# A change to a kernel

A Trainium2 kernel in raw Bass. Each change is traced through the code before it is run; then its result is given, and at the end why.

## The inputs

From the reference program:

~~~python
D_MODEL = 1024
BATCH = 1
SEQ = 256
DEPTH = 4
N_MIXERS = 3
FOX_HEADS = 16
FOX_HEAD_DIM = D_MODEL // FOX_HEADS
Q_BLOCK = 128
S5_GROUP = 16
S5_GROUPS = D_MODEL // S5_GROUP
S5_STATE = 64
SCAN_CHUNK = 128
POOL_WINDOWS = (2, 4, 8, 16)
POOL_GROUP = D_MODEL // len(POOL_WINDOWS)
D_FF = ((8 * D_MODEL + 3 * 256 - 1) // (3 * 256)) * 256
DN_ALPHA = (2.0 * DEPTH) ** 0.25
DN_BETA = (8.0 * DEPTH) ** -0.25
LN_EPS = 1e-5
N_FOX = (DEPTH + 2) // 3
N_S5 = (DEPTH + 1) // 3
N_POOL = DEPTH // 3
kernel_name = "fox_s5_pool_interleaved_deepnorm"
_drawn_inputs = setup_inputs
def setup_inputs(seed: int = 0) -> dict:
    key = jax.random.key(seed)
    ks = jax.random.split(key, 32)
    f32 = jnp.float32
    def nrm(k, shape, sc):
        return jax.random.normal(k, shape, f32) * sc
    d = D_MODEL
    a_im_base = math.pi * jnp.arange(S5_STATE, dtype=f32)
    return {
        "x": nrm(ks[0], (BATCH, SEQ, d), 1.0),
        "ln_g": 1.0 + nrm(ks[1], (DEPTH, 2, d), 0.02),
        "ln_b": nrm(ks[2], (DEPTH, 2, d), 0.02),
        "fox_w_qkv": nrm(ks[3], (N_FOX, d, 3 * d), d ** -0.5),
        "fox_w_f": nrm(ks[4], (N_FOX, d, FOX_HEADS), 0.1 * d ** -0.5),
        "fox_b_f": jax.random.uniform(ks[5], (N_FOX, FOX_HEADS), f32, 1.0, 6.0),
        "fox_w_o": nrm(ks[6], (N_FOX, d, d), DN_BETA * d ** -0.5),
        "s5_w_in": nrm(ks[7], (N_S5, d, d), d ** -0.5),
        "s5_a_re": -0.5 + nrm(ks[8], (N_S5, S5_GROUPS, S5_STATE), 0.01),
        "s5_a_im": a_im_base + nrm(ks[9], (N_S5, S5_GROUPS, S5_STATE), 0.01),
        "s5_log_dt": jax.random.uniform(ks[10], (N_S5, S5_GROUPS), f32, math.log(1e-3), math.log(1e-1)),
        "s5_b_re": nrm(ks[11], (N_S5, S5_GROUPS, S5_STATE, S5_GROUP), (2 * S5_GROUP) ** -0.5),
        "s5_b_im": nrm(ks[12], (N_S5, S5_GROUPS, S5_STATE, S5_GROUP), (2 * S5_GROUP) ** -0.5),
        "s5_c_re": nrm(ks[13], (N_S5, S5_GROUPS, S5_GROUP, S5_STATE), S5_STATE ** -0.5),
        "s5_c_im": nrm(ks[14], (N_S5, S5_GROUPS, S5_GROUP, S5_STATE), S5_STATE ** -0.5),
        "s5_d": nrm(ks[15], (N_S5, d), 1.0),
        "s5_w_glu": nrm(ks[16], (N_S5, d, 2 * d), DN_BETA * d ** -0.5),
        "s5_b_glu": nrm(ks[17], (N_S5, 2 * d), 0.02),
        "pool_w_in": nrm(ks[18], (N_POOL, d, d), d ** -0.5),
        "pool_w_grp": nrm(ks[19], (N_POOL, len(POOL_WINDOWS), POOL_GROUP, POOL_GROUP), POOL_GROUP ** -0.5),
        "pool_scale": 1.0 + nrm(ks[20], (N_POOL, d), 0.02),
        "pool_w_out": nrm(ks[21], (N_POOL, d, d), DN_BETA * d ** -0.5),
        "ffn_w1": nrm(ks[22], (DEPTH, d, D_FF), d ** -0.5),
        "ffn_w3": nrm(ks[23], (DEPTH, d, D_FF), d ** -0.5),
        "ffn_w2": nrm(ks[24], (DEPTH, D_FF, d), DN_BETA * D_FF ** -0.5),
    }
def setup_inputs(seed=0):
    import zlib
    import numpy as np
    out = dict(_drawn_inputs(seed))
    spreads = {}
    factors = {'fox_w_f': 37.087,
     's5_a_re': 64.0,
     's5_a_im': 64.0,
     's5_log_dt': 64.0,
     's5_b_re': 64.0,
     's5_b_im': 64.0,
     's5_c_re': 64.0,
     's5_c_im': 64.0,
     's5_b_glu': 28.294,
     'pool_scale': 76.324}
    for name, (base, spread) in spreads.items():
        noise = np.random.default_rng([zlib.crc32(name.encode()), seed]).standard_normal(out[name].shape)
        drawn = base * np.exp(spread * noise) if base else spread * noise
        out[name] = __import__('jax').numpy.asarray(drawn.astype(out[name].dtype))
    for name, factor in factors.items():
        out[name] = (out[name] * factor).astype(out[name].dtype)
    return out
~~~

## The kernel

This version passes the check below. Parts that the changes do not touch are left out, as marked.

~~~python
from contextlib import ExitStack
import numpy as np
import concourse.bass as bass
from concourse import mybir
F32 = mybir.dt.float32
F32R = mybir.dt.float32r
I32 = mybir.dt.int32
ALU = mybir.AluOpType
ACT = mybir.ActivationFunctionType
AX_X = mybir.AxisListType.X
P = 128
SEQ = 256
D = 1024
KC = D // P
TM = SEQ // P
HALF = 512
DEPTH = 4
D_FF = 2816
FCH = D_FF // P
HEADS, HD = 16, 64
PAIRS = HEADS // 2
GROUPS, GC, ST = 64, 16, 64
STEP = P // GC
NBLK = SEQ // STEP
WINDOWS = (2, 4, 8, 16)
ALPHA = (2.0 * DEPTH) ** 0.25
LN_EPS = 1e-5
NEG = -1.0e30
RAW = 6
SPL = 3
T_FOX = KC + 2 * PAIRS + KC
T_S5 = KC + 2 * KC
T_POOL = KC + 2 + KC
T_FFN = 3 * FCH
MIXERS = ("fox", "s5", "pool", "fox")
MIX_TILES = {"fox": T_FOX, "s5": T_S5, "pool": T_POOL}
C_ID = 0
C_PERM = C_ID + P
C_MASK = C_PERM + P
C_HOT = C_MASK + 2 * P
C_SGN = C_HOT + HEADS
C_NSGN = C_SGN + 1
C_EPS = C_NSGN + 1
C_ID16 = C_EPS + 1
C_INV = C_ID16 + GC
C_N = C_INV + 4 * 16
EXP_C = [1 / 5040, 1 / 720, 1 / 120, 1 / 24, 1 / 6, 0.5]
LN2_HI, LN2_LO = 0.693145751953125, 1.42860677e-06
TWO_PI = (6.28125, 0.0019350051879882812, 3.019916e-07)
MAGIC = 12582912.0
# ... lines 51 to 65 left out
def build(nc, t, layers=DEPTH, last_ffn=True):
# ... lines 67 to 73 left out
    with ExitStack() as ctx:
        def sb(name, shape, dt=F32):
            return ctx.enter_context(nc.sbuf_tensor(name, shape, dt))
        def sem(name):
            return ctx.enter_context(nc.semaphore(name))
        bank = [ctx.enter_context(nc.psum_tensor(f"bank{i}", [P, HALF], F32)) for i in range(8)]
# ... lines 80 to 96 left out
        slot = [sb(f"slot{i}", [P, 2 * D]) for i in range(5)]
# ... lines 98 to 103 left out
        pscale = sb("pscale", [P, KC])
        mag8 = sb("mag8", [P, GROUPS])
        turn = sb("turn", [P, GROUPS])
        def overlay(*specs):
            with ExitStack() as inner:
                return [inner.enter_context(nc.sbuf_tensor(n, s, d)) for n, s, d in specs]
        KQ = HD + HEADS
        ohi, olo = overlay(("ohi", [P, KC, SEQ], F32R), ("olo", [P, KC, SEQ], F32R))
        cosT, sinT = overlay(("cosT", [P, GROUPS, NBLK], F32), ("sinT", [P, GROUPS, NBLK], F32))
        sb("held", [P, 2 * KC * SEQ])
        qa, ka, vt, sc, pT, zg, ones = overlay(
            ("qa", [KQ, HEADS, SEQ], F32), ("ka", [KQ, HEADS, SEQ], F32), ("vt", [P, TM, D], F32),
            ("sc", [P, 2, 3 * P], F32), ("pT", [P, 2, 3 * P], F32), ("zg", [HEADS, 4, SEQ], F32), ("ones", [HEADS, SEQ], F32))
        BT = sb("BT", [P, GROUPS, P])
        CT = sb("CT", [P, GROUPS, STEP, GC])
        ones_row = CT[0:1, 0, :, :].rearrange("p d c -> p (d c)")
        bglu = BT[0:1, 0:16, :].rearrange("p g n -> p (g n)")
        res = slot[0][:, :].rearrange("p (m d) -> p m d", m=TM)
# ... lines 122 to 135 left out
        h_ready, hhi_ready, hlo_ready = sem("h_ready"), sem("hhi_ready"), sem("hlo_ready")
        dve_own, act_own, pool_own = sem("dve_own"), sem("act_own"), sem("pool_own")
        stored = sem("stored")
        gate_ps, gate_z, gate_l, ka_rows, qa_rows = sem("gate_ps"), sem("gate_z"), sem("gate_l"), sem("ka_rows"), sem("qa_rows")
        v_sb, q_sb, k_sb = sem("v_sb"), sem("q_sb"), sem("k_sb")
        s_ps, s_sb, e_sb, p_sb = sem("s_ps"), sem("s_sb"), sem("e_sb"), sem("p_sb")
        pT_ps, pT_sb, o_ps, ohi_sb, olo_sb = sem("pT_ps"), sem("pT_sb"), sem("o_ps"), sem("ohi_sb"), sem("olo_sb")
        prm_act, prm_dve = sem("prm_act"), sem("prm_dve")
        lam_ready = sem("lam_ready")
        wb_ps, bt_sb, bt_sb2, m_ps, m_sb, m_sb2, m_d, m_st, zero_st, tables = (
            sem(n) for n in ("wb_ps", "bt_sb", "bt_sb2", "m_ps", "m_sb", "m_sb2", "m_d", "m_st", "zero_st", "tables"))
        ug_sb = sem("ug_sb")
        tp_ld = [sem(f"tp_ld{j}") for j in range(4)]
        u_sb, u2_ld, uT_ps, uT_sb = sem("u_sb"), sem("u2_ld"), sem("uT_ps"), sem("uT_sb")
        st_ps, st_sb, sw_ps, rot_sb, g_sb, gw_ps, hs_sb = (sem(n) for n in ("st_ps", "st_sb", "sw_ps", "rot_sb", "g_sb", "gw_ps", "hs_sb"))
        y_ps, y_sb, yt_ld, yT_ps, yhi_sb, ylo_sb = (sem(n) for n in ("y_ps", "y_sb", "yt_ld", "yT_ps", "yhi_sb", "ylo_sb"))
        glu_ps, sig_sb = sem("glu_ps"), sem("sig_sb")
        pads_zero = sem("pads_zero")
        pu_sb, pm_sb, phi_sb, plo_sb = sem("pu_sb"), sem("pm_sb"), sem("phi_sb"), sem("plo_sb")
        pg_ps, zhi_sb, zlo_sb = sem("pg_ps"), sem("zhi_sb"), sem("zlo_sb")
        ident = cst[:, C_ID:C_ID + P]
        sgn = cst[:, C_SGN:C_SGN + 1]
        nsgn = cst[:, C_NSGN:C_NSGN + 1]
        def g3(s, a=0, n=GROUPS, w=NBLK):
            return slot[s][:, a:a + n * w].rearrange("p (g n) -> p g n", g=n)
        u_tm = slot[0][:, :].rearrange("p (m d) -> p m d", m=TM)
        U2 = slot[4][:, :].rearrange("p (s c) -> p s c", s=STEP)
        Msb = slot[2][:, :].rearrange("p (g n) -> p g n", g=16)
        U2s = slot[4][:, :].rearrange("p (s g c) -> p g s c", s=STEP, g=16)
        Ug = slot[0][:, :].rearrange("p (g s c) -> p g s c", g=16, s=STEP)
        Ust, Ssb, rot = g3(2), g3(3), g3(4)
        BA, BB = (slot[1][:, i * D:(i + 1) * D].rearrange("p (g c) -> p g c", g=GROUPS) for i in range(2))
        CA, CB = (slot[3][:, i * D:(i + 1) * D].rearrange("p (g c) -> p g c", g=GROUPS) for i in range(2))
        y_tm = slot[4][:, :].rearrange("p (m d) -> p m d", m=TM)
        PADT = 16
        ub = [slot[1][:, i * 272:(i + 1) * 272] for i in range(6)]
        FIRST = [(cst[:, :], t["consts"]), (ln_col[:, :, :, :], t["ln_col"]), (wf[:, :, :, :], t["wf"]), (bf[:, :], t["bf"]),
                 (prm[:, :, :], t["s5_prm"])]
        LATER = [(dcol[:, :], t["s5_dcol"]), (slot[1][:, :], t["s5_B"]), (slot[3][:, :], t["s5_C"]),
                 (pscale[:, :], t["pool_scale"])]
        ctx.enter_context(nc.allow_low_precision(reason="float32r halves of float32 values"))
        block = ctx.enter_context(nc.Block())
        @block.sync
        def _(sp):
            sp.dma_start(x_tm[:, :, :], t["x"].rearrange("(m p) d -> p m d", m=TM)).then_inc(x_landed, 16)
            for dst, src in FIRST:
                sp.dma_start(dst, src).then_inc(small_landed, 16)
            for c in range(RAW):
                sp.dma_start(raw[:, c, :], t["w"][c]).then_inc(raw_landed[c], 16)
            for dst, src in LATER:
                sp.dma_start(dst, src).then_inc(later_landed, 16)
            rounds = n_tiles // RAW
            with sp.Fori(1, rounds) as i:
                for c in range(RAW):
                    sp.wait_ge(w_lo, RAW * i + (c + 1 - RAW))
                    sp.dma_start(raw[:, c, :], t["w"][RAW * i + c]).then_inc(raw_landed[c], 16)
            for c in range(n_tiles - rounds * RAW):
                sp.wait_ge(w_lo, RAW * (rounds - 1) + c + 1)
                sp.dma_start(raw[:, c, :], t["w"][RAW * rounds + c]).then_inc(raw_landed[c], 16)
        @block.gpsimd
        def _(pool):
# ... lines 197 to 204 left out
            def step(ins):
                own[0] += 1
                ins.then_inc(pool_own, 1)
                pool.wait_ge(pool_own, own[0])
            TT = nc.gpsimd.tensor_tensor
            TS = nc.gpsimd.tensor_scalar
            def cmul(yr, yi, ar, ai, br, bi, t1, t2):
                step(TT(t1, ar, br, ALU.mult))
                step(TT(t2, ai, bi, ALU.mult))
                step(TT(yr, t1, t2, ALU.subtract))
                step(TT(t1, ar, bi, ALU.mult))
                step(TT(t2, ai, br, ALU.mult))
                step(TT(yi, t1, t2, ALU.add))
            def s5_parameters():
                G = GROUPS
                def r(i, n=1):
                    return slot[0][:, i * G:(i + n) * G]
# ... lines 222 to 230 left out
                for k in (1, 2, 4):
                    bc = lambda v: v[:, k - 1:k, :].to_broadcast([P, k, G])
                    cmul(pr[:, k:2 * k, :], pi[:, k:2 * k, :], pr[:, 0:k, :], pi[:, 0:k, :], bc(pr), bc(pi), ta[:, 0:k, :], tb[:, 0:k, :])
                zr, zi = r(0), r(1)
                step(TS(r(5), pr[:, 0, :], -1.0, None, ALU.add))
                step(TT(r(3), r(5), ar, ALU.mult))
                step(TT(r(4), pi[:, 0, :], ai, ALU.mult))
                step(TT(r(3), r(3), r(4), ALU.add))
                step(TT(zr, r(3), den, ALU.mult))
                step(TT(r(3), pi[:, 0, :], ar, ALU.mult))
# ... lines 241 to 243 left out
                step(TS(zi, r(3), sgn, None, ALU.mult))
                wide = lambda v: v.unsqueeze(2).to_broadcast([P, G, GC])
                wA = slot[4][:, 0:D].rearrange("p (g c) -> p g c", g=G)
                wB = slot[4][:, D:2 * D].rearrange("p (g c) -> p g c", g=G)
# ... lines 248 to 251 left out
                step(TT(BA, BA, wide(zr), ALU.mult))
                step(TT(BA, BA, wA, ALU.add))
                step(TT(BB, BB, wide(zr), ALU.mult))
                step(TT(BB, BB, wB, ALU.subtract))
# ... lines 256 to 262 left out
                step(TT(r(4), r(3), r(3), ALU.mult))
                step(TT(mag8[:, :], r(4), r(4), ALU.mult))
                nc.gpsimd.memset(slot[4][:, 0:1], 0.0).then_inc(lam_ready, 1)
            def s5_tables():
# ... lines 267 to 273 left out
                for i in range(GROUPS // nb):
                    gs = slice(i * nb, (i + 1) * nb)
                    pw = lambda v, k: v[:, gs, :].unsqueeze(3).to_broadcast([P, nb, k, GC])
                    cw = lambda v, k: v[:, gs, :].unsqueeze(2).to_broadcast([P, nb, k, GC])
                    step(TT(CT[:, gs, :, :], pw(prg, STEP), cw(CA, STEP), ALU.mult))
                    step(TT(tC, pw(pig, STEP), cw(CB, STEP), ALU.mult))
                    step(TT(CT[:, gs, :, :], CT[:, gs, :, :], tC, ALU.add))
                    step(TT(BTs[:, gs, 0:7, :], pw(prb, 7), cw(BA, 7), ALU.mult))
                    step(TT(tW, pw(pib, 7), cw(BB, 7), ALU.mult))
                    step(TT(BTs[:, gs, 0:7, :], BTs[:, gs, 0:7, :], tW, ALU.add))
                    nc.gpsimd.tensor_copy(BTs[:, gs, 7, :], BA[:, gs, :])
                def r(i):
                    return slot[4][:, D // 2 + i * GROUPS:D // 2 + (i + 1) * GROUPS]
# ... lines 287 to 302 left out
            for l in range(layers):
# ... lines 304 to 313 left out
                for k in range(2):
# ... lines 315 to 325 left out
                    for m in range(TM):
                        pool.wait_ge(xn_ready[m], n + 1)
                        step(TT(x_tm[:, m, :], res[:, m, :], gb[:, 0, :], ALU.mult))
                        TT(x_tm[:, m, :], x_tm[:, m, :], gb[:, 1, :], ALU.add).then_inc(x_ready, 1)
                    n += 1
        @block.scalar
        def _(act):
            nxt = [0]
            own = [0]
            def step(ins):
                own[0] += 1
                ins.then_inc(act_own, 1)
                act.wait_ge(act_own, own[0])
            def hi(c, k=0):
                act.wait_ge(raw_landed[c % RAW], 16 * (c // RAW + 1) + 16 * k)
                if c >= SPL:
                    act.wait_ge(w_used, c - SPL + 1 + RAW * k)
                nc.scalar.activation(whi[:, c % SPL, :], raw[:, c % RAW, :], ACT.Copy).then_inc(w_hi, 1)
            def hi_to(c):
                while nxt[0] <= min(c, n_tiles - 1):
                    hi(nxt[0])
                    nxt[0] += 1
            def ln(n, ahead):
# ... lines 349 to 359 left out
                for b in range(4):
                    if b % 2:
                        act.wait_ge(xnT_ready, 4 * (n + 1) + b + 1)
                        for q in range(2):
                            cols = slice(q * SEQ, (q + 1) * SEQ)
                            k = 2 * b + q
                            if n < 0:
                                ins = nc.scalar.copy(xval[:, b, cols], bank[4 + b][:, cols])
                            else:
                                ins = nc.scalar.activation(xval[:, b, cols], bank[4 + b][:, cols], ACT.Identity,
# ... lines 370 to 376 left out
                def chunk(c, k=0, dc=0):
                    t0 = T0 + 3 * c
                    hi(t0 + 2, k)
                    act.wait_ge(w_used, t0 + (0 if c else 1) + RAW * k)
                    nc.scalar.activation(silu[:, :], bank[4][:, 0:SEQ], ACT.Silu).then_inc(silu_ready, 1)
                    hi(t0 + 3, k)
                    act.wait_ge(h_ready, E0 + c + 1 + 2 * k)
                    nc.scalar.activation(hhi[:, c % 2, :], hval[:, :], ACT.Copy).then_inc(hhi_ready, 1)
                    hi(t0 + 4, k)
# ... lines 386 to 398 left out
            def fox(l, f):
# ... lines 400 to 409 left out
                for j in range(2):
                    act.wait_ge(w_used, T0 + KC)
                    nc.scalar.copy(vt[:, 0, j * HALF:(j + 1) * HALF], bank[j][:, :]).then_inc(v_sb, 1)
                E1 = PAIRS * f
                E2 = HEADS * f
                for j in range(PAIRS + 2):
# ... lines 416 to 418 left out
                    if j < PAIRS:
                        act.wait_ge(w_used, tq + 1)
                        for s in range(2):
                            nc.scalar.copy(qa[0:HD, 2 * j + s, :], bank[4][s * HD:(s + 1) * HD, 0:SEQ]).then_inc(q_sb, 1)
                        hi_to(tq + 3)
                    if j >= 2:
                        for s in range(2):
                            act.wait_ge(pT_ps, E2 + 2 * (j - 2) + s + 1)
                            if j >= 3:
                                act.wait_ge(o_ps, E1 + j - 2)
                            nc.scalar.copy(pT[:, s, :], bank[s][:, 0:3 * P]).then_inc(pT_sb, 1)
                    if 1 <= j <= PAIRS:
                        for s in range(2):
# ... lines 432 to 436 left out
                    if j >= 2:
                        act.wait_ge(o_ps, E1 + j - 1)
                        nc.scalar.copy(ohi[:, j - 2, :], bank[2 + j % 2][:, 0:SEQ]).then_inc(ohi_sb, 1)
                for c in range(KC - 1):
                    hi_to(T0 + KC + 2 * PAIRS + c + 2)
            def s5(l):
                T0 = starts[l]
                for c in range(KC):
                    hi_to(T0 + c + 2)
                    act.wait_ge(wb_ps, 2 * c + 1)
                    nc.scalar.copy(BT[:, 8 * c:8 * c + 4, :], bank[4 + (2 * c) % 4][:, :].rearrange("p (g n) -> p g n", g=4)).then_inc(bt_sb, 1)
                act.wait_ge(x_ready, TM * 2 * l)
                act.wait_ge(w_used, T0 + KC)
                for j in range(2):
                    nc.scalar.copy(u_tm[:, 0, j * HALF:(j + 1) * HALF], bank[j][:, :]).then_inc(u_sb, 1)
                act.wait_ge(u_sb, 4)
                for j in range(4):
                    for m in range(TM):
                        act.dma_start(U2[32 * j + 16 * m:32 * j + 16 * m + 16, :, :], u_tm[:, m, 256 * j:256 * j + 256]).then_inc(u2_ld, 16)
                for b in range(2):
                    act.wait_ge(m_ps, 2 * b + 1)
                    nc.scalar.copy(Msb[:, 8 * b:8 * b + 4, :], bank[4 + 2 * b][:, :].rearrange("p (g n) -> p g n", g=4)).then_inc(m_sb, 1)
                    if b == 0:
                        act.wait_ge(u2_ld, 16 * 8)
                        nc.scalar.copy(Ug[:, 0:8, :, :], U2s[:, 0:8, :, :]).then_inc(ug_sb, 1)
                act.wait_ge(m_d, 1)
                act.wait_ge(zero_st, 16 * 8)
                toep = t["toep"].rearrange("p (g n) -> p g n", g=GROUPS)
                for s in range(STEP):
                    for j in range(4):
                        act.dma_start(toep[s * GC:(s + 1) * GC, 16 * j:16 * j + 16, s * GC:P],
                                      Msb[32 * j:32 * j + GC, :, 0:P - s * GC]).then_inc(m_st, 16)
                act.wait_ge(m_st, 16 * 32)
                for j in range(4):
                    act.wait_ge(uT_ps, j + 1)
                    nc.scalar.copy(Ust[:, 16 * j:16 * j + 16, :], bank[4 + j][:, :].rearrange("p (g n) -> p g n", g=16)).then_inc(uT_sb, 1)
                for j in range(4):
                    act.wait_ge(st_ps, j + 1)
                    act.dma_start(BT[:, 16 * j:16 * j + 16, :], t["toep"][:, j * 2 * D:(j + 1) * 2 * D].rearrange("p (g n) -> p g n", g=16)).then_inc(tp_ld[j], 16)
                    nc.scalar.copy(Ssb[:, 16 * j:16 * j + 16, :], bank[j][:, :].rearrange("p (g n) -> p g n", g=16)).then_inc(st_sb, 1)
                ys = slot[3][:, :].rearrange("p (s g c) -> p g s c", s=STEP, g=16)
                for b in range(4):
                    act.wait_ge(y_ps, b + 1)
                    nc.scalar.activation(ys[:, 4 * b:4 * b + 4, :, :], bank[b][:, :].rearrange("p (g s c) -> p g s c", g=4, s=STEP), ACT.Gelu_apprx_tanh).then_inc(y_sb, 1)
                act.dma_start(bglu, t["b_glu"]).then_inc(bglu_landed, 16)
                act.wait_ge(y_sb, 4)
                for j in range(4):
                    for m in range(TM):
                        act.dma_start(y_tm[:, m, 256 * j:256 * j + 256], slot[3][32 * j + 16 * m:32 * j + 16 * m + 16, :]).then_inc(yt_ld, 16)
                for b in range(4):
                    act.wait_ge(yT_ps, b + 1)
                    nc.scalar.copy(ohi[:, 2 * b:2 * b + 2, :], bank[4 + b][:, :].rearrange("p (k t) -> p k t", k=2)).then_inc(yhi_sb, 1)
                for j in range(2):
                    for c in range(KC):
                        hi_to(min(T0 + KC + j * KC + c + 2, T0 + T_S5))
                    for m in range(TM):
                        if m == 0:
                            act.wait_ge(glu_ps, j + 1)
                        else:
                            act.wait_ge(w_used, T0 + KC + (j + 1) * KC)
                        nc.scalar.activation(slot[1][:, (2 * j + m) * HALF:(2 * j + m + 1) * HALF], bank[4 - 4 * j + 2 * m + 1][:, :], ACT.Sigmoid).then_inc(sig_sb, 1)
            def poolmix(l):
                T0 = starts[l]
                act.wait_ge(later_landed, 16 * len(LATER))
                act.wait_ge(pads_zero, 1)
                for c in range(KC):
                    hi_to(T0 + c + 2)
                    act.wait_ge(w_used, T0 + c + 1)
                    if c >= 2:
                        act.wait_ge(pm_sb, c - 1)
                    nc.scalar.copy(ub[c % 2][:, PADT:], bank[c % 2][:, 0:SEQ]).then_inc(pu_sb, 1)
                    if c >= 1:
                        act.wait_ge(pm_sb, c)
                        nc.scalar.copy(ohi[:, c - 1, :], slot[3][:, ((c - 1) % 2) * SEQ:((c - 1) % 2 + 1) * SEQ]).then_inc(phi_sb, 1)
                act.wait_ge(pm_sb, KC)
                nc.scalar.copy(ohi[:, KC - 1, :], slot[3][:, ((KC - 1) % 2) * SEQ:((KC - 1) % 2 + 1) * SEQ]).then_inc(phi_sb, 1)
                for c in range(2):
                    hi_to(T0 + KC + c + 2)
# ... lines 515 to 546 left out
        def _(dve):
            nxt = [0]
            own = [0]
            V = nc.vector
            def step(ins):
                own[0] += 1
                ins.then_inc(dve_own, 1)
                dve.wait_ge(dve_own, own[0])
            def lo(c, k=0):
                dve.wait_ge(w_hi, c + 1 + RAW * k)
                V.tensor_tensor(wlo[:, c % SPL, :], raw[:, c % RAW, :], whi[:, c % SPL, :].bitcast(F32), ALU.subtract).then_inc(w_lo, 1)
            def lo_to(c):
                while nxt[0] <= min(c, n_tiles - 1):
                    lo(nxt[0])
                    nxt[0] += 1
            def residual(n, m, j, src):
                if n > 0 and j == 0:
                    dve.wait_ge(x_ready, TM * (n - 1) + m + 1)
                cols = slice(j * HALF, (j + 1) * HALF)
                step(V.scalar_tensor_tensor(res[:, m, cols], x_tm[:, m, cols], ALPHA, src, ALU.mult, ALU.add))
                return V.bn_stats(stats[:, m, j, :], res[:, m, cols])
            def mean_rstd(n, m):
                dve.wait_ge(std_ready, TM * n + m + 1)
                step(V.reciprocal(rstd[:, m, :], std[:, m, :]))
            def ln(n, ahead, last_tile=None, glu=None):
                if n >= 0:
# ... lines 573 to 590 left out
                    if n == n_ln - 1:
                        dve.wait_ge(gb_landed, 32 * n_ln)
                        for m in range(TM):
                            dve.wait_ge(var_ready, TM * n + m + 1)
                            step(V.scalar_tensor_tensor(x_tm[:, m, :], res[:, m, :], mv[:, m, 0:1], gb[:, 0, :], ALU.subtract, ALU.mult))
                            mean_rstd(n, m)
                            V.scalar_tensor_tensor(x_tm[:, m, :], x_tm[:, m, :], rstd[:, m, :], gb[:, 1, :], ALU.mult, ALU.add).then_inc(x_ready, 1)
                        return
                    mean_rstd(n, 1)
# ... lines 600 to 603 left out
                def x_lo(b):
                    dve.wait_ge(xval_ready[b % 2], 2 * (n + 1) + b // 2 + 1)
                    dve.wait_ge(xhi_ready, 4 * (n + 1) + b + 1)
                    V.tensor_tensor(xlo[:, 2 * b:2 * b + 2, :], xval[:, b, :].rearrange("p (k t) -> p k t", k=2),
                                    xhi[:, 2 * b:2 * b + 2, :].bitcast(F32), ALU.subtract).then_inc(xT_ready, 1)
# ... lines 609 to 625 left out
                def gate(c, k=0):
                    dve.wait_ge(silu_ready, E0 + c + 1 + 2 * k)
                    dve.wait_ge(w_used, T0 + 3 * c + (1 if c else 2) + RAW * k)
                    V.tensor_tensor(hval[:, :], bank[5][:, 0:SEQ], silu[:, :], ALU.mult).then_inc(h_ready, 1)
                def gate_lo(c, k=0):
                    dve.wait_ge(hhi_ready, E0 + c + 1 + 2 * k)
                    V.tensor_tensor(hlo[:, c % 2, :], hval[:, :], hhi[:, c % 2, :].bitcast(F32), ALU.subtract).then_inc(hlo_ready, 1)
                def chunk(c, k=0):
                    t0 = T0 + 3 * c
                    lo(t0 + 2, k)
                    gate(c, k)
                    lo(t0 + 3, k)
                    gate_lo(c, k)
                    lo(t0 + 4, k)
                    dve.wait_ge(hlo_ready, E0 + c + 1 + 2 * k)
# ... lines 641 to 649 left out
            def fox(l, f):
# ... lines 651 to 653 left out
                dve.wait_ge(gate_ps, f + 1)
                step(V.tensor_scalar(zg[:, 0, :], bank[3][0:HEADS, 0:SEQ], bf[:, f:f + 1], None, ALU.add))
                step(V.tensor_scalar(zg[:, 3, :], zg[:, 0, :], -1.0, None, ALU.mult))
                V.tensor_tensor(zg[:, 1, :], zg[:, 0, :], zg[:, 3, :], ALU.max).then_inc(gate_z, 1)
                step(V.tensor_scalar(zg[:, 3, :], zg[:, 3, :], 0.0, 8.0, ALU.max, ALU.mult))
                step(V.memset(ones[:, :], 1.0))
                dve.wait_ge(gate_l, f + 1)
                step(V.scalar_tensor_tensor(zg[:, 1, :], zg[:, 2, :], 8.0, zg[:, 3, :], ALU.mult, ALU.add))
                step(V.tensor_tensor_scan(zg[:, 0, :], ones[:, :], zg[:, 1, :], 0.0, ALU.mult, ALU.add))
                V.tensor_copy(ka[HD:KQ, :, :], zg[:, 0, :].unsqueeze(1).to_broadcast([HEADS, HEADS, SEQ])).then_inc(ka_rows, 1)
                for c in range(KC):
                    lo_to(T0 + c + 2)
# ... lines 666 to 670 left out
                for j in range(PAIRS + 2):
# ... lines 672 to 685 left out
                    if 1 <= j <= PAIRS:
                        for s in range(2):
# ... lines 688 to 690 left out
                            V.tensor_tensor_reduce(sc[:, s, 0:P], bank[6 + s][:, 0:P], cst[:, C_MASK + P:C_MASK + 2 * P], 1.0, NEG,
                                                   ALU.add, ALU.max, smx[:, s, 0:1])
                            step(V.tensor_tensor_reduce(sc[:, s, P:3 * P], bank[6 + s][:, P:3 * P], cst[:, C_MASK:C_MASK + 2 * P], 1.0, NEG,
                                                        ALU.add, ALU.max, smx[:, s, 1:2]))
                            V.tensor_scalar(smx[:, s, 2:4], smx[:, s, 0:2], -0.125, None, ALU.mult).then_inc(s_sb, 1)
                    if j >= 2:
# ... lines 697 to 700 left out
            def vexp(y, x, a, b, ci):
                step(V.tensor_scalar(a, x, 1.4426950408889634, MAGIC, ALU.mult, ALU.add))
                step(V.tensor_scalar(a, a, MAGIC, None, ALU.subtract))
                step(V.tensor_scalar(a, a, -127.0, 128.0, ALU.max, ALU.min))
                step(V.scalar_tensor_tensor(b, a, -LN2_HI, x, ALU.mult, ALU.add))
                step(V.scalar_tensor_tensor(b, a, -LN2_LO, b, ALU.mult, ALU.add))
                step(V.tensor_scalar(ci.bitcast(I32), a, 127.0, float(1 << 23), ALU.add, ALU.mult))
                step(V.tensor_scalar(y, b, EXP_C[0], None, ALU.mult))
                for cf in EXP_C[1:] + [1.0]:
                    step(V.scalar_tensor_tensor(y, y, cf, b, ALU.add, ALU.mult))
                step(V.tensor_scalar(y, y, 1.0, None, ALU.add))
                step(V.tensor_tensor(y, y, ci, ALU.mult))
            def cmul(yr, yi, ar, ai, br, bi, t1, t2):
                step(V.tensor_tensor(t1, ar, br, ALU.mult))
                step(V.tensor_tensor(t2, ai, bi, ALU.mult))
                step(V.tensor_tensor(yr, t1, t2, ALU.subtract))
                step(V.tensor_tensor(t1, ar, bi, ALU.mult))
                step(V.tensor_tensor(t2, ai, br, ALU.mult))
                step(V.tensor_tensor(yi, t1, t2, ALU.add))
            def s5_angles(part):
                def r(i, n=1):
                    return slot[0][:, i * GROUPS:(i + n) * GROUPS]
# ... lines 723 to 731 left out
                if part == 3:
                    step(V.tensor_scalar(t1, th, 1.0 / (2 * np.pi), MAGIC, ALU.mult, ALU.add))
                    step(V.tensor_scalar(t1, t1, MAGIC, None, ALU.subtract))
                    for cpart in TWO_PI:
                        step(V.scalar_tensor_tensor(th, t1, -cpart, th, ALU.mult, ALU.add))
                    step(V.tensor_scalar(r(4), th, np.pi, -np.pi, ALU.min, ALU.max))
                if part == 4:
                    step(V.tensor_scalar(t1, r(4), np.pi / 2, -2 * np.pi, ALU.is_gt, ALU.mult))
                    step(V.scalar_tensor_tensor(t2, r(4), np.pi / 2, t1, ALU.add, ALU.add))
                    step(V.tensor_scalar(r(5), t2, np.pi, -np.pi, ALU.min, ALU.max))
                if part == 5:
                    step(V.tensor_tensor(t1, ar, ar, ALU.mult))
                    step(V.tensor_tensor(t2, ai, ai, ALU.mult))
                    step(V.tensor_tensor(t1, t1, t2, ALU.add))
                    V.reciprocal(den, t1).then_inc(prm_dve, 1)
            def s5(l, n):
                T0 = starts[l]
                G = GROUPS
                for c in range(KC):
                    lo_to(T0 + c + 2)
                    dve.wait_ge(wb_ps, 2 * c + 2)
                    V.tensor_copy(BT[:, 8 * c + 4:8 * c + 8, :], bank[5 + (2 * c) % 4][:, :].rearrange("p (g n) -> p g n", g=4)).then_inc(bt_sb2, 1)
                dve.wait_ge(x_ready, TM * 2 * l)
                dve.wait_ge(w_used, T0 + KC)
                for j in range(2):
                    V.tensor_copy(u_tm[:, 1, j * HALF:(j + 1) * HALF], bank[2 + j][:, :]).then_inc(u_sb, 1)
                tD = hval[:, :].rearrange("p (g c) -> p g c", g=16)
                step(V.tensor_tensor(tD, dcol[:, :].unsqueeze(2).to_broadcast([P, 16, GC]),
                                     cst[:, C_ID16:C_ID16 + GC].unsqueeze(1).to_broadcast([P, 16, GC]), ALU.mult))
                dve.wait_ge(m_ps, 2)
                V.tensor_copy(Msb[:, 4:8, :], bank[5][:, :].rearrange("p (g n) -> p g n", g=4))
                dve.wait_ge(u2_ld, 16 * 8)
                V.tensor_copy(Ug[:, 8:16, :, :], U2s[:, 8:16, :, :]).then_inc(ug_sb, 1)
                dve.wait_ge(m_ps, 4)
                step(V.tensor_copy(Msb[:, 12:16, :], bank[7][:, :].rearrange("p (g n) -> p g n", g=4)))
                dve.wait_ge(m_sb, 2)
                V.tensor_tensor(Msb[:, :, 0:GC], Msb[:, :, 0:GC], tD, ALU.add).then_inc(m_d, 1)
                dec = g3(1)
                step(V.tensor_copy(dec, mag8[:, :].unsqueeze(2).to_broadcast([P, G, NBLK])))
                step(V.memset(dec[:, :, 0:1], 0.0))
                tmp0 = g3(0)
                for j in range(4):
                    q = slice(16 * j, 16 * j + 16)
                    dve.wait_ge(st_sb, j + 1)
                    step(V.tensor_tensor(rot[:, q, :], Ssb[:, q, :], cosT[:, q, :], ALU.mult))
                    dve.wait_ge(sw_ps, j + 1)
                    step(V.tensor_tensor(tmp0[:, q, :], bank[4 + j][:, :].rearrange("p (g n) -> p g n", g=16), sinT[:, q, :], ALU.mult))
                    step(V.tensor_tensor(rot[:, q, :], rot[:, q, :], tmp0[:, q, :], ALU.subtract))
                for j in range(4):
                    c = slice(HALF * j, HALF * (j + 1))
                    V.tensor_tensor_scan(slot[3][:, c], slot[1][:, c], slot[4][:, c], 0.0, ALU.mult, ALU.add).then_inc(g_sb, 1)
                Hs = g3(1)
                dve.wait_ge(g_sb, 4)
                step(V.memset(Hs[:, :, 0:1], 0.0))
                for j in range(4):
                    q = slice(16 * j, 16 * j + 16)
                    step(V.tensor_tensor(rot[:, q, :], Ssb[:, q, :], cosT[:, q, :], ALU.mult))
                    dve.wait_ge(gw_ps, j + 1)
                    step(V.tensor_tensor(tmp0[:, q, :], bank[4 + j][:, :].rearrange("p (g n) -> p g n", g=16), sinT[:, q, :], ALU.mult))
                    V.tensor_tensor(Hs[:, q, 1:NBLK], rot[:, q, 0:NBLK - 1], tmp0[:, q, 0:NBLK - 1], ALU.add).then_inc(hs_sb, 1)
                dve.wait_ge(y_ps, 4)
                V.memset(ones_row, 1.0).then_inc(ones_set, 1)
                for b in range(4):
                    dve.wait_ge(yhi_sb, b + 1)
                    V.tensor_tensor(olo[:, 2 * b:2 * b + 2, :], bank[4 + b][:, :].rearrange("p (k t) -> p k t", k=2),
                                    ohi[:, 2 * b:2 * b + 2, :].bitcast(F32), ALU.subtract).then_inc(ylo_sb, 1)
                def glu(m, j):
                    dve.wait_ge(sig_sb, 2 * j + m + 1)
                    q = slice((2 * j + m) * HALF, (2 * j + m + 1) * HALF)
                    step(V.tensor_tensor(slot[3][:, q], bank[4 - 4 * j + 2 * m][:, :], slot[1][:, q], ALU.mult))
                    return slot[3][:, q]
                for j in range(2):
                    for c in range(KC):
                        lo_to(min(T0 + KC + j * KC + c + 2, T0 + T_S5))
                    for m in range(TM):
                        if j == 0:
                            residual(n, m, 0, glu(m, 0))
                return glu
            def poolmix(l):
                T0 = starts[l]
                V.memset(slot[1][:, 0:6 * 272], 0.0).then_inc(pads_zero, 1)
                dve.wait_ge(pads_zero, 1)
                for c in range(KC):
# ... lines 815 to 820 left out
                    for i in range(w + 1):
                        sh = 1 << i
                        off += sh
                        d = ub[2 + i]
                        step(V.tensor_tensor(d[:, off:], s[:, off:], s[:, off - sh:272 - sh], ALU.add))
                        s = d
                    if c >= 2:
# ... lines 828 to 867 left out
        def _(pe):
            mm = nc.tensor.matmul
            def x_split(n, kc):
                if n is not None and kc % 2 == 0:
                    pe.wait_ge(xT_ready, 4 * n + kc // 2 + 1)
            def fm(c, k, dst, bhi, blo, chunks=None, w_at=None, n=None):
                chunks = list(range(KC)) if chunks is None else chunks
                w_at = (lambda i: slice(i * P, (i + 1) * P)) if w_at is None else w_at
                s = c % SPL
                for i, kc in enumerate(chunks):
                    x_split(n, kc)
                    wh, wl = whi[:, s, w_at(i)], wlo[:, s, w_at(i)]
                    mm(dst, wh, bhi[:, kc, :], start=(i == 0), stop=False)
                    mm(dst, wh, blo[:, kc, :], start=False, stop=False)
                    ins = mm(dst, wl, bhi[:, kc, :], start=False, stop=(i == len(chunks) - 1))
                return ins
            def tm(c, a_hi, a_lo, banks, first, last, done=None):
                s = c % SPL
                for m in range(TM):
                    cols = slice(m * P, (m + 1) * P)
                    for j in range(2):
                        mm(banks[2 * m + j][:, :], a_hi[:, cols], whi[:, s, j * HALF:(j + 1) * HALF], start=first, stop=False)
                    for j in range(2):
                        mm(banks[2 * m + j][:, :], a_hi[:, cols], wlo[:, s, j * HALF:(j + 1) * HALF], start=False, stop=False)
                    for j in range(2):
                        ins = mm(banks[2 * m + j][:, :], a_lo[:, cols], whi[:, s, j * HALF:(j + 1) * HALF], start=False, stop=last)
                    if done is not None:
                        done(m, ins)
                return ins
            def tm_end(acts, ready):
                ready(0)
                for i, b in ((0, 0), (0, 1), (1, 0), (1, 1), (0, 2), (1, 2), (0, 3), (1, 3)):
# ... lines 900 to 903 left out
                    cols, half = slice(m * P, (m + 1) * P), slice(b % 2 * HALF, (b % 2 + 1) * HALF)
                    mm(bank[b][:, :], a_hi[:, cols], whi[:, s, half], start=False, stop=False)
                    mm(bank[b][:, :], a_hi[:, cols], wlo[:, s, half], start=False, stop=False)
                    ins = mm(bank[b][:, :], a_lo[:, cols], whi[:, s, half], start=False, stop=(i == 1))
# ... lines 908 to 911 left out
            def used(ins):
                ins.then_inc(w_used, 1)
            def lnT(n, src):
                for m in range(TM):
                    if n >= 0:
                        pe.wait_ge(xn_ready[m], n + 1)
                    for b in range(4):
                        for q in range(2):
                            ins = nc.tensor.transpose(bank[4 + b][:, q * SEQ + m * P:q * SEQ + (m + 1) * P],
                                                      src[:, m, (2 * b + q) * P:(2 * b + q + 1) * P], ident)
                        if m == TM - 1:
                            ins.then_inc(xnT_ready, 1)
# ... lines 924 to 927 left out
                def up(c, k=0, first=False):
                    t0 = T0 + (3 * c - 1 if not first else 0)
                    pe.wait_ge(w_lo, t0 + 1 + RAW * k)
                    if E0 + c >= 1:
                        pe.wait_ge(silu_ready, E0 + c + 2 * k)
                    ins = fm(t0, k, bank[4][:, 0:SEQ], xhi, xlo, n=n if first else None)
                    used(ins)
                    pe.wait_ge(w_lo, t0 + 2 + RAW * k)
                    if E0 + c >= 1:
                        pe.wait_ge(h_ready, E0 + c + 2 * k)
                    ins = fm(t0 + 1, k, bank[5][:, 0:SEQ], xhi, xlo)
                    used(ins)
                def down(c, k=0, first=False):
                    t = T0 + 3 * c + 4
                    pe.wait_ge(w_lo, t + 1 + RAW * k)
                    pe.wait_ge(hlo_ready, E0 + c + 1 + 2 * k)
                    ins = tm(t, hhi[:, c % 2, :], hlo[:, c % 2, :], acc, first, False)
                    used(ins)
# ... lines 946 to 957 left out
                def ready(i):
                    pe.wait_ge(w_lo, t + i + 1)
                    pe.wait_ge(hlo_ready, E0 + h + i + 1)
                tm_end([(t + i, hhi[:, (h + i) % 2, :], hlo[:, (h + i) % 2, :]) for i in range(2)], ready)
            def fox(l, f, n):
# ... lines 963 to 973 left out
                    def logits_read(m, ins):
                        if m == 0:
                            pe.wait_ge(gate_z, f + 1)
                    used(tm(T0 + c, xhi[:, c, :], xlo[:, c, :], bank[0:4], c == 0, c == KC - 1, logits_read if c == 0 else None))
                for j in range(PAIRS + 2):
# ... lines 979 to 1000 left out
                    if 1 <= j <= PAIRS:
# ... lines 1002 to 1006 left out
                        for s in range(2):
                            h = 2 * (j - 1) + s
                            if j >= 2:
                                pe.wait_ge(s_sb, E2 + 2 * (j - 2) + s + 1)
                            mm(bank[6 + s][:, 0:P], qa[:, h, 0:P], ka[:, h, 0:P], start=True, stop=True)
                            mm(bank[6 + s][:, P:3 * P], qa[:, h, P:SEQ], ka[:, h, :], start=True, stop=True).then_inc(s_ps, 1)
                    if j >= 2:
                        o = bank[2 + j % 2]
                        if j >= 4:
                            pe.wait_ge(olo_sb, E1 + j - 3)
                        for s in range(2):
                            h = 2 * (j - 2) + s
                            pe.wait_ge(pT_sb, E2 + h + 1)
                            dst = slice(s * HD, (s + 1) * HD)
                            mm(o[dst, 0:SEQ], vt[:, 0, h * HD:(h + 1) * HD], pT[:, s, 0:SEQ], start=True, stop=False)
                            ins = mm(o[dst, P:SEQ], vt[:, 1, h * HD:(h + 1) * HD], pT[:, s, SEQ:3 * P], start=False, stop=True)
                        ins.then_inc(o_ps, 1)
                T1 = T0 + KC + 2 * PAIRS
# ... lines 1025 to 1030 left out
            def s5(l, n):
# ... lines 1032 to 1047 left out
                for b in range(4):
                    for q in range(4):
                        for j in range(4):
                            g = 16 * j + 4 * b + q
                            lhs = slot[1][:, g * GC:g * GC + 32]
                            mm(bank[4 + b][32 * j:32 * j + 32, q * P:q * P + GC], lhs, CA[:, g, :], start=True, stop=True)
                            ins = mm(bank[4 + b][32 * j:32 * j + 32, q * P + GC:(q + 1) * P], lhs,
                                     CT[:, g, 0:STEP - 1, :].rearrange("p d c -> p (d c)"), start=True, stop=True)
                    ins.then_inc(m_ps, 1)
                pe.wait_ge(ug_sb, 2)
                pe.wait_ge(m_d, 1)
                for j in range(4):
                    for g in range(16):
                        ins = nc.tensor.transpose(bank[4 + j][:, g * NBLK:(g + 1) * NBLK], slot[0][32 * j:32 * j + 32, g * P:(g + 1) * P],
                                                  cst[32 * j:32 * j + 32, C_ID + 32 * j:C_ID + 32 * j + 32])
                    ins.then_inc(uT_ps, 1)
                for j in range(4):
                    pe.wait_ge(uT_sb, j + 1)
                    for g in range(16):
                        ins = mm(bank[j][:, g * NBLK:(g + 1) * NBLK], BT[:, 16 * j + g, :], Ust[:, 16 * j + g, :], start=True, stop=True)
                    ins.then_inc(st_ps, 1)
                perm = cst[:, C_PERM:C_PERM + P]
                for j in range(4):
                    pe.wait_ge(st_sb, j + 1)
                    mm(bank[4 + j][:, :], perm, slot[3][:, j * HALF:(j + 1) * HALF], start=True, stop=True).then_inc(sw_ps, 1)
                pe.wait_ge(st_sb, 4)
                def y_at(g):
                    j, b, q = g // 16, g % 16 // 4, g % 4
                    return bank[b][32 * j:32 * j + 32, q * P:(q + 1) * P], (0, 32 * j)
                for g in range(GROUPS):
                    if g % 16 == 0:
                        pe.wait_ge(tp_ld[g // 16], 16)
                    dst, pos = y_at(g)
                    mm(dst, Ust[:, g, :], BT[:, g, :], start=(g % 4 == 0), stop=False, tile_position=pos, skip_group_check=True)
                for j in range(4):
                    pe.wait_ge(g_sb, 4)
                    mm(bank[4 + j][:, :], perm, slot[3][:, j * HALF:(j + 1) * HALF], start=True, stop=True).then_inc(gw_ps, 1)
                pe.wait_ge(hs_sb, 4)
                for b in range(4):
                    for q in range(4):
                        for j in range(4):
                            g = 16 * j + 4 * b + q
                            dst, pos = y_at(g)
                            ins = mm(dst, slot[1][:, g * NBLK:(g + 1) * NBLK], CT[:, g, :, :].rearrange("p d c -> p (d c)"),
                                     start=False, stop=True, tile_position=pos, skip_group_check=True)
                    ins.then_inc(y_ps, 1)
                def bias(j, b):
                    v = b % 2
                    mm(bank[4 - 4 * j + b][:, :], ones_row, bglu[:, v * D + j * HALF:v * D + (j + 1) * HALF], start=True, stop=False)
                pe.wait_ge(ones_set, 1)
                pe.wait_ge(bglu_landed, 16)
                for b in range(4):
                    pe.wait_ge(y_sb, b + 1)
                    bias(1, b)
                pe.wait_ge(yt_ld, 16 * 8)
                for b in range(4):
                    for q in range(2):
                        for m in range(TM):
                            ins = nc.tensor.transpose(bank[4 + b][:, q * SEQ + m * P:q * SEQ + (m + 1) * P], y_tm[:, m, (2 * b + q) * P:(2 * b + q + 1) * P], ident)
                    ins.then_inc(yT_ps, 1)
                T1 = T0 + KC
                for b in range(4):
                    pe.wait_ge(ylo_sb, b + 1)
                    bias(0, b)
                for j in range(2):
                    banks = bank[4 - 4 * j:8 - 4 * j]
                    for c in range(KC):
                        pe.wait_ge(w_lo, T1 + j * KC + c + 1)
                        def done(m, ins):
                            if m == 0:
                                ins.then_inc(glu_ps, 1)
                        ins = tm(T1 + j * KC + c, ohi[:, c, :], olo[:, c, :], banks, False, c == KC - 1, done if c == KC - 1 else None)
                        used(ins)
            def poolmix(l, n):
# ... lines 1122 to 1172 left out
    def fm(a, c):
        tiles.append(a[:, c * P:(c + 1) * P].reshape(KC, P, P).transpose(1, 0, 2).reshape(P, D))
    def tm(a, kc):
        tiles.append(a[kc * P:(kc + 1) * P, :])
# ... lines 1177 to 1212 left out
def kernel(**inputs):
# ... lines 1214 to 1216 left out
    def col(a):
        return np.ascontiguousarray(np.moveaxis(a.reshape(*a.shape[:-1], KC, P), -1, 0))
    def state_rows(top, bottom):
        return np.concatenate([top.swapaxes(0, 1), bottom.swapaxes(0, 1)], 0)
    are, aim, ldt = w["s5_a_re"][0], w["s5_a_im"][0], w["s5_log_dt"][0]
# ... lines 1222 to 1243 left out
    for name, a in arrays.items():
        a = np.ascontiguousarray(a)
        in_map[f"in_{name}"] = a
        t[name] = nc.dram_tensor(f"in_{name}", a.shape, mybir.dt.from_np(a.dtype), kind="ExternalInput").ap()
    t["toep"] = nc.dram_tensor("toep", (P, GROUPS * P), F32, kind="Internal").ap()
    t["out"] = nc.dram_tensor("out", (SEQ, D), F32, kind="ExternalOutput").ap()
# ... lines 1250 to 1253 left out
~~~

## The check

Each version is built for the chip and then run in the instruction-level simulator with its race detector on. The run must end, and the outputs must be finite and agree with the reference within bounds. A version can fail by a data race, a semaphore race, a deadlock, NaN or inf, wrong values, a read of memory that it has not written, or a refusal by the build. The simulator fills memory that was never written with NaN and refuses most reads of bytes that still belong to an earlier tile.

## Change 1, to the kernel above

~~~diff
--- before.py
+++ after.py
@@ -163,7 +163,7 @@
         Msb = slot[2][:, :].rearrange("p (g n) -> p g n", g=16)
         U2s = slot[4][:, :].rearrange("p (s g c) -> p g s c", s=STEP, g=16)
         Ug = slot[0][:, :].rearrange("p (g s c) -> p g s c", g=16, s=STEP)
-        Ust, Ssb, rot = g3(2), g3(3), g3(4)
+        Ust, Ssb, rot = g3(1), g3(3), g3(4)
         BA, BB = (slot[1][:, i * D:(i + 1) * D].rearrange("p (g c) -> p g c", g=GROUPS) for i in range(2))
         CA, CB = (slot[3][:, i * D:(i + 1) * D].rearrange("p (g c) -> p g c", g=GROUPS) for i in range(2))
         y_tm = slot[4][:, :].rearrange("p (m d) -> p m d", m=TM)
@@ -466,7 +466,6 @@
                     for j in range(4):
                         act.dma_start(toep[s * GC:(s + 1) * GC, 16 * j:16 * j + 16, s * GC:P],
                                       Msb[32 * j:32 * j + GC, :, 0:P - s * GC]).then_inc(m_st, 16)
-                act.wait_ge(m_st, 16 * 32)
                 for j in range(4):
                     act.wait_ge(uT_ps, j + 1)
                     nc.scalar.copy(Ust[:, 16 * j:16 * j + 16, :], bank[4 + j][:, :].rearrange("p (g n) -> p g n", g=16)).then_inc(uT_sb, 1)
@@ -766,9 +765,6 @@
                 step(V.tensor_copy(Msb[:, 12:16, :], bank[7][:, :].rearrange("p (g n) -> p g n", g=4)))
                 dve.wait_ge(m_sb, 2)
                 V.tensor_tensor(Msb[:, :, 0:GC], Msb[:, :, 0:GC], tD, ALU.add).then_inc(m_d, 1)
-                dec = g3(1)
-                step(V.tensor_copy(dec, mag8[:, :].unsqueeze(2).to_broadcast([P, G, NBLK])))
-                step(V.memset(dec[:, :, 0:1], 0.0))
                 tmp0 = g3(0)
                 for j in range(4):
                     q = slice(16 * j, 16 * j + 16)
@@ -777,10 +773,15 @@
                     dve.wait_ge(sw_ps, j + 1)
                     step(V.tensor_tensor(tmp0[:, q, :], bank[4 + j][:, :].rearrange("p (g n) -> p g n", g=16), sinT[:, q, :], ALU.mult))
                     step(V.tensor_tensor(rot[:, q, :], rot[:, q, :], tmp0[:, q, :], ALU.subtract))
+                    if j == 1:
+                        dec = g3(2)
+                        dve.wait_ge(m_st, 16 * 32)
+                        step(V.tensor_copy(dec, mag8[:, :].unsqueeze(2).to_broadcast([P, G, NBLK])))
+                        step(V.memset(dec[:, :, 0:1], 0.0))
                 for j in range(4):
                     c = slice(HALF * j, HALF * (j + 1))
-                    V.tensor_tensor_scan(slot[3][:, c], slot[1][:, c], slot[4][:, c], 0.0, ALU.mult, ALU.add).then_inc(g_sb, 1)
-                Hs = g3(1)
+                    V.tensor_tensor_scan(slot[3][:, c], slot[2][:, c], slot[4][:, c], 0.0, ALU.mult, ALU.add).then_inc(g_sb, 1)
+                Hs = g3(2)
                 dve.wait_ge(g_sb, 4)
                 step(V.memset(Hs[:, :, 0:1], 0.0))
                 for j in range(4):
@@ -1088,7 +1089,7 @@
                         for j in range(4):
                             g = 16 * j + 4 * b + q
                             dst, pos = y_at(g)
-                            ins = mm(dst, slot[1][:, g * NBLK:(g + 1) * NBLK], CT[:, g, :, :].rearrange("p d c -> p (d c)"),
+                            ins = mm(dst, slot[2][:, g * NBLK:(g + 1) * NBLK], CT[:, g, :, :].rearrange("p d c -> p (d c)"),
                                      start=False, stop=True, tile_position=pos, skip_group_check=True)
                     ins.then_inc(y_ps, 1)
                 def bias(j, b):
~~~

### Trace

1. The diff, hunk by hunk.
- `Ust` becomes `g3(1)` instead of `g3(2)`, so `Ust` now lies in slot 1.
- ACT loses `act.wait_ge(m_st, 16 * 32)`, which stood between the `toep` stores and the `Ust` copies.
- DVE no longer builds `dec` in slot 1 after `m_d`.
- DVE builds `dec` as `g3(2)` inside the first rotation loop at `j == 1`, behind a new `dve.wait_ge(m_st, 16 * 32)`.
- The scan reads `slot[2][:, c]`, and `Hs` is `g3(2)`.
- The PE output matmuls read `slot[2][:, g * NBLK:...]`.

2. Shapes. Each slot is [128, 2048] and `g3` views it as 64 groups of 32. `Ust`, `dec` and `Hs` each fill one slot exactly. `slot[2][:, c]` with c = 512·j matches `dec`, and `slot[2][:, g * 32:...]` matches `Hs`. All operands stay float32 SBUF operands starting at partition 0, so engine legality is unchanged and no space is added.

3. Can the early `Ust` write in slot 1 hit a live reader? Slot 1 holds `BA` and `BB`. PE reads it as `lhs` for the 64 groups that end in `m_ps` = 4. ACT writes `Ust[:, 0:16, :]` after `uT_ps` >= 1. The transposes that raise `uT_ps` follow those matmuls on PE, and matmuls complete in program order. The pool readers of `BA` and `BB` sit in `s5_parameters` and `s5_tables`, where the printed ones precede `tables`. The waits that consume `tables` are partly left out. The old `dec` write to slot 1 came after `m_ps` >= 4, the same point in PE's stream, so nothing printed exposes a new reader.

4. Who else writes slot 1 while `Ust` is live? `dec` and `Hs` have left it. The last `Ust` readers are the 64 matmuls `mm(dst, Ust[:, g, :], BT[:, g, :], ...)`. The next printed writer is the `ACT.Sigmoid` output to slot 1, behind `glu_ps` >= 1, which PE raises much later in its own order. That use is closed.

5. Are the reads of `Ust` after their writes? PE waits `uT_sb` >= j+1 before the state matmuls of quarter j, and by j = 3 all four copies have landed. The later y matmuls come after that wait. Both uses go through the name `Ust`, so no old slot 2 address remains for them.

6. `dec` in slot 2 against `Msb`. The 8·4 = 32 stores read `Msb` and each adds 16 to `m_st`, total 512. DVE waits for exactly 512, the full count, before writing `dec`. The `Msb` writers are ACT copies (`m_sb` waited at 2) and DVE's own copies and add. ACT waits `m_d` before issuing the stores, so those writes are complete too. The slot 2 reuse is ordered.

7. Could the new DVE wait hang? ACT issues all 32 stores before it reaches `uT_ps`. DVE at j = 1 has needed `st_sb` 2 and `sw_ps` 2, both produced without anything after this wait. The stores need `m_d` 1 and `zero_st` 128, both raised earlier. No cycle forms.

8. Scan and `Hs`. `dec` is written by two `step` instructions before the rotations of j = 2 and 3, so it is complete before the first scan. Scan j reads slots 2 and 4 and writes slot 3. `dve.wait_ge(g_sb, 4)` holds the `Hs` memset until all scans finish. PE reads `Hs` only after `hs_sb` >= 4. The memset is a `step`, completed before the first `hs_sb` increment. This is sound.

9. The removed ACT wait covered more than slot 2. What else followed it? The stores write DRAM: `act.dma_start(toep[s * GC:(s + 1) * GC, 16 * j:16 * j + 16, s * GC:P], Msb[...]).then_inc(m_st, 16)`. Later ACT issues `act.dma_start(BT[:, 16 * j:16 * j + 16, :], t["toep"][:, j * 2 * D:(j + 1) * 2 * D]...)`. For j = 0 this reads groups 0 to 15 over all 128 rows, the bytes that the eight stores with j = 0 (s = 0 to 7) wrote. For j = 3 it reads groups 48 to 63, including the very last store, s = 7, j = 3. These are reads after writes on DRAM.

10. Does another wait order them? Before the j = 0 load ACT passes `uT_ps` 1 to 4 and `st_ps` 1. `uT_ps` comes from PE after `ug_sb` 2 and `m_d` 1. `st_ps` comes from PE after `uT_sb` 1, raised by ACT's own copy. None of these instructions waits on `m_st`. `zero_st` 128 covers only the earlier zero fill. PE's `tp_ld` wait orders the load before its reader, not the stores before the load.

11. Does DVE's new wait carry over to ACT? DVE waits `m_st` at j = 1, after `st_sb` 2. ACT's loads wait only on `st_ps` 1 to 4, and PE's state matmuls wait only on `uT_sb`. No DVE increment after the `m_st` wait is waited on by ACT before the four loads. The wait protects slot 2 alone.

12. Do the two DMAs sharing the ACT queue give an order? The Trainium skill's page on DMA bandwidth and descriptors says that two DMAs through the same engine are not ordered: a later one can read stale data an earlier one has yet to write, and nothing orders DMAs across the 16 engines. The order the page offers is the full completion count on the first semaphore, and ACT no longer waits for it. Here the stores cover 16-row blocks while the load covers 128 rows, so the split over engines differs as well.

13. What would a late store do? The load would put the zero fill into `BT` in place of Toeplitz blocks, finite and wrong. The intervening work is four copies, 64 transposes and the first 16 state matmuls, against 32 stores each carrying about 2 µs of fixed cost. Whether the values differ depends on timing, while the missing order exists on every schedule.

14. Weighing. Slot moves, scan, `Hs` and semaphore counts close. The missing edge between the `toep` stores and the `toep` loads does not close by any printed line, and it comes first in the run as an unordered DRAM write and read. Wrong values are only its possible consequence. The forecast is a data race on `toep`, with some doubt over whether the detector treats one queue's DMAs as ordered.

Verdict before the run: it fails with a data race (chance of passing: 8 in 100).

### Result

The version failed with a data race.

~~~text
RaceCondition: Single-core race (core 0)
READ(toep) without proper synchronization with prior op WRITE(toep) that updates m_st to 16, but this READ only waited on m_st >= 0. Both are SDMA packets (numbered per (queue, engine) ring, over the whole run, in the order their producers registered them): prior is packets on HWDGE queue of Activation (qActDynamicHW) engines 0,1,2,3,4,5,6,7,8,9,10,11,12,13,14,15 (#8 on engine 0); current is packets on HWDGE queue of Activation (qActDynamicHW) engines 0,1,2,3,4,5,6,7,8,9,10,11,12,13,14,15 (#40 on engine 0): the two DMAs spray these bytes over their engines differently (or the simulator does no [cut]
Prior Instruction I-988 : ACT DMACopy wait:S[zero_st]>=128 out=[dt.float32@toep_set:[[8192, 16], [1, 2048]]] in=[dt.float32@slot2_set:[[2048, 16], [1, 2048]]] queue=qActDynamicHW mode=Copy oob_is_err=True cce_op=AluOpType.bypass single_packet=False ant_dge_precooked=True  update:S[m_st]+=16
Current Instruction I-1029 : ACT DMACopy wait:S[st_ps]>=1 out=[dt.float32@BT_set:[[8192, 128], [1, 2048]]] in=[dt.float32@toep_set:[[8192, 128], [1, 2048]]] queue=qActDynamicHW mode=Copy oob_is_err=True cce_op=AluOpType.bypass single_packet=False ant_dge_precooked=True  update:S[tp_ld0]+=16
~~~

## Trying a fix

Steps 9 to 12 found it: I-988 is a `toep` store updating `m_st`; I-1029 is the j = 0 `BT` load, waiting on `st_ps` >= 1 but `m_st` >= 0. ACT needs count 512 again, once before all four loads; the `Ust` copies can stay ahead.

~~~diff
--- before.py
+++ after.py
@@ -470,4 +470,5 @@
                     act.wait_ge(uT_ps, j + 1)
                     nc.scalar.copy(Ust[:, 16 * j:16 * j + 16, :], bank[4 + j][:, :].rearrange("p (g n) -> p g n", g=16)).then_inc(uT_sb, 1)
+                act.wait_ge(m_st, 16 * 32)
                 for j in range(4):
                     act.wait_ge(st_ps, j + 1)
~~~

All 32 stores add 16, so 512 means every `toep` byte has landed before any `BT` load is issued. The stores were issued earlier by ACT and need nothing later, so no cycle forms; DVE's own wait for 512 remains. The `Ust` copies still run before the wait, in slot 1. What remains is a left-out use of slot 1 or slot 2 that the first race hid, which looks unlikely. Chance of passing: 90 in 100.

The patched version passed the check.

The run confirms that the restored order closes the race, and the check reports no second fault; the patched version was not run on a chip. The patch cures the fault but gives up an overlap: the `Ssb` copies, and with them the DVE rotations, now wait for all 32 stores, which leaves DVE's own `m_st` wait redundant. With load and copy swapped and the wait between, the first `Ssb` copy could go ahead (not run).

## Why change 1 failed

A DMA that reads what an earlier DMA wrote may see stale data even on the same engine and queue; the order available is the first DMA's completion semaphore, as the Trainium skill's page on DMA bandwidth and descriptors has it. Before the change, `act.wait_ge(m_st, 16 * 32)` gave ACT that order. Without it a chip could load stale `toep` bytes (not run).

The trace in hindsight. The forecast was right. Steps 9 to 12 decided it. Step 13 is unproved at "would put the zero fill into `BT`" and "finite and wrong": the lines that write the zeros are left out, so what the stored blocks hold beforehand is not printed. Step 9 overstates with "the bytes that the eight stores with j = 0": those stores cover only columns `s * GC:P` of each row block, while the load reads all 128 columns. Step 3 partly rests on the left-out `s5_tables` and PE waits; the patched version's pass showed no race there. The message settles step 14's doubt: the detector did not accept the shared ACT queue as order for this pair.

To carry over. When a completion wait is removed or moved, list every later access it guarded, DRAM scratch reads included. Sharing one DMA queue does not order a load behind the earlier DMA that stored its bytes; waiting for that store's full semaphore count before the load is issued does, and the issuing engine may wait for it directly or through a semaphore raised after such a wait.
